# A change to a kernel

A Trainium2 kernel in raw Bass. Each change is traced through the code before it is run; then its result is given, and at the end why.

## The inputs

From the reference program:

~~~python
D_MODEL = 1024
BATCH = 1
SEQ = 256
DEPTH = 2
HEAD_DIM = 64
N_HEADS_SB = 8
N_HEADS_MOBA = 8
W_SB = N_HEADS_SB * HEAD_DIM
W_MOBA = N_HEADS_MOBA * HEAD_DIM
N_BRANCH = 2
IN_COLS = 3 * W_SB + 3 * W_MOBA + N_BRANCH * D_MODEL
SB_Q_BLOCK = 128
MOBA_BLOCK = 256
MOBA_TOPK = 3
MOBA_Q_CHUNK = 16
REL_BUCKETS = 32
REL_MAX_DIST = 128
D_FF = 3584
N_EXPERTS = 8
TOP_K = 2
D_FF_EXPERT = 3584
N_DENSE = (DEPTH + 1) // 2
N_MOE = DEPTH // 2
N_MOD = 6
EPS = 1e-6
NEG_INF = -1e30
kernel_name = 'hybrid_stickbreak_moba_moe_block'
_drawn_inputs = setup_inputs
def setup_inputs(seed: int = 0) -> dict:
    key = jax.random.key(seed)
    ks = jax.random.split(key, 20)
    f32 = jnp.float32
    def w(k, shape, fan_in, mult=1.0):
        return jax.random.normal(k, shape, f32) * (mult * fan_in ** -0.5)
    def gain(k, shape):
        return 1.0 + 0.05 * jax.random.normal(k, shape, f32)
    return {
        'x': jax.random.normal(ks[0], (BATCH, SEQ, D_MODEL), f32),
        'c': jax.random.normal(ks[1], (BATCH, D_MODEL), f32),
        'w_mod': w(ks[2], (DEPTH, D_MODEL, N_MOD * D_MODEL), D_MODEL, 0.5),
        'b_mod': 0.01 * jax.random.normal(ks[3], (DEPTH, N_MOD * D_MODEL), f32),
        'g_mix_pre': gain(ks[4], (DEPTH, D_MODEL)),
        'g_mix_post': gain(ks[5], (DEPTH, D_MODEL)),
        'g_ffn_pre': gain(ks[6], (DEPTH, D_MODEL)),
        'g_ffn_post': gain(ks[7], (DEPTH, D_MODEL)),
        'w_in': w(ks[8], (DEPTH, D_MODEL, IN_COLS), D_MODEL),
        'w_proj_sb': w(ks[9], (DEPTH, W_SB, D_MODEL), W_SB),
        'w_proj_moba': w(ks[10], (DEPTH, W_MOBA, D_MODEL), W_MOBA),
        'w_out': w(ks[11], (DEPTH, D_MODEL, D_MODEL), D_MODEL),
        'rel_bias': 0.5 * jax.random.normal(ks[12], (REL_BUCKETS, N_HEADS_MOBA), f32),
        'w1_dense': w(ks[13], (N_DENSE, D_MODEL, D_FF), D_MODEL),
        'w3_dense': w(ks[14], (N_DENSE, D_MODEL, D_FF), D_MODEL),
        'w2_dense': w(ks[15], (N_DENSE, D_FF, D_MODEL), D_FF),
        'w_router': w(ks[16], (N_MOE, D_MODEL, N_EXPERTS), D_MODEL),
        'w1_moe': w(ks[17], (N_MOE, N_EXPERTS, D_MODEL, D_FF_EXPERT), D_MODEL),
        'w3_moe': w(ks[18], (N_MOE, N_EXPERTS, D_MODEL, D_FF_EXPERT), D_MODEL),
        'w2_moe': w(ks[19], (N_MOE, N_EXPERTS, D_FF_EXPERT, D_MODEL), D_FF_EXPERT),
    }
def setup_inputs(seed=0):
    import zlib
    import numpy as np
    out = dict(_drawn_inputs(seed))
    spreads = {}
    factors = {}
    for name, (base, spread) in spreads.items():
        noise = np.random.default_rng([zlib.crc32(name.encode()), seed]).standard_normal(out[name].shape)
        drawn = base * np.exp(spread * noise) if base else spread * noise
        out[name] = __import__('jax').numpy.asarray(drawn.astype(out[name].dtype))
    for name, factor in factors.items():
        out[name] = (out[name] * factor).astype(out[name].dtype)
    return out
~~~

## The kernel

This version passes the check below. Parts that the changes do not touch are left out, as marked.

~~~python
from contextlib import ExitStack
import concourse.bass as bass
from concourse import mybir
F32 = mybir.dt.float32
F32R = mybir.dt.float32r
I32 = mybir.dt.int32
ALU = mybir.AluOpType
ACT = mybir.ActivationFunctionType
AX = mybir.AxisListType.X
P = 128
D = 1024
KC = D // P
S = 256
C = S // P
DH = 64
HEADS = 8
DEPTH = 2
NB = 512
UNIT = 2048
FF = 3584
FBLK = FF // NB
E = 8
# ... lines 23 to 27 left out
FFN_UNITS = 6 * FBLK
# ... lines 29 to 32 left out
FIRST = 8
# ... lines 34 to 41 left out
FFN_BASE = [0, 2 * FBLK]
# ... lines 43 to 46 left out
def _ring():
# ... lines 48 to 57 left out
    assert next(mods, None) is None
# ... lines 59 to 66 left out
def build(nc, x_d, c_d, mod_units, b_mod, g_rows, pre_units,
          rel_bias, w_router, moe_units, onehot_d, dist_scratch, xn_rows, y_rows, out_d):
    with ExitStack() as ctx:
# ... lines 70 to 90 left out
        qk = sb("qk", [P, 4 * 4 * S])
# ... lines 92 to 94 left out
        hid = qk[:, 0:C * NB].rearrange("p (c n) -> p c n", c=C)
        silu = qk[:, C * NB:2 * C * NB].rearrange("p (c n) -> p c n", c=C)
        rows = qk[:, 2048:3072]
# ... lines 98 to 111 left out
        ident = sb("ident", [P, P])
# ... lines 113 to 159 left out
        bank = [ps[:, i, :] for i in range(8)]
# ... lines 161 to 249 left out
        g_done = sem("g_done")
        gT_done = sem("gT_done")
        gh_done = sem("gh_done")
        gl_done = sem("gl_done")
# ... lines 254 to 267 left out
        gath_done = sem("gath_done")
        tokid_set = sem("tokid_set")
        rows_out = sem("rows_out")
        rows_in = sem("rows_in")
# ... lines 272 to 308 left out
        def wait_at_least(eng, semaphore, value):
            if not isinstance(value, int) or value > 0:
                eng.wait_ge(semaphore, value)
        def split_hi(act, s, r=0, halves=(0, 1)):
# ... lines 313 to 315 left out
            for h in halves:
                part = slice(h * D, (h + 1) * D)
                nc.scalar.activation(whi[:, home(s), part], raw[:, slot(s), part], ACT.Copy).then_inc(hi_done, 1)
        def split_lo(dve, s, r=0, halves=(0, 1)):
            if 0 in halves:
                wait_at_least(dve, unit_used, freed(s, r))
            for h in halves:
                part = slice(h * D, (h + 1) * D)
                dve.wait_ge(hi_done, splits(s, r) * 2 + (h + 1))
                nc.vector.tensor_tensor(wlo[:, home(s), part], raw[:, slot(s), part],
                                        whi[:, home(s), part].bitcast(F32), ALU.subtract).then_inc(lo_done, 1)
# ... lines 327 to 349 left out
        T_BANK = [None, (6, 4), (6, 4), (6, 0)]
# ... lines 351 to 362 left out
        def _(sp):
# ... lines 364 to 369 left out
            for pos, (kind, n) in enumerate(RING):
                if pos >= RAW:
# ... lines 372 to 374 left out
                    elif was == "unit":
# ... lines 376 to 393 left out
            def load_block(item, e, b):
                for j in range(6):
                    load(BLOCK0 + 6 + j, item * FBLK + b, moe_units[e * FFN_UNITS + b * 6 + (4 + j)])
# ... lines 397 to 400 left out
            def load_later_blocks(item, e, p=None):
                for b in range(2):
                    load_block(item, e, b)
                if p is not None:
                    store_rows(p)
                with sp.Fori(2, FBLK - 1) as b:
                    load_block(item, e, b)
            def load_down(item, prev, first):
                for j in range(2):
                    load(BLOCK0 + first + j, item * FBLK, moe_units[prev * FFN_UNITS + (FFN_UNITS - 2 + j)])
            def load_item(item, e, prev, p):
                for j in range(4):
                    load(BLOCK0 + j, item * FBLK, moe_units[e * FFN_UNITS + j])
                load_down(item, prev, 4)
                load_later_blocks(item, e, p)
# ... lines 416 to 424 left out
            last = sp.value_load(ctli[0:1, bass.ds(more + 2, 1)], min_val=0, max_val=E - 1)
            load_down(more + 1, last, 0)
# ... lines 427 to 434 left out
        def _(act):
            def first_norm():
# ... lines 437 to 448 left out
                def quarter(n, done):
                    part = slice(n * NB, (n + 1) * NB)
                    nc.scalar.activation(whi[:, home(0), part], raw[:, slot(0), part], ACT.Copy).then_inc(done, 1)
# ... lines 452 to 470 left out
            def square_y(q, i):
                c, half = divmod(i, 2)
                cols = slice(half * NB, (half + 1) * NB)
                if q == 1:
                    act.wait_ge(yadd_done, 4 * (FBLK - 1) + i + 1)
# ... lines 476 to 553 left out
            def mixer(l):
                base = MIX1 if l else MIX0
                def block_out(i):
# ... lines 557 to 563 left out
                    if l:
                        first = 2 * ((i + 1) % 2)
                    else:
                        first = 2 * i if i < 4 else 2 * (i % 2)
                    src = ps[:, first:first + 2, :]
# ... lines 569 to 572 left out
                    elif j in (2, 5):
# ... lines 574 to 629 left out
                for u in range(MIX_UNITS - 2):
# ... lines 631 to 640 left out
                    elif u < 20 and u % 2 == 1 and (l or u > 8):
# ... lines 642 to 656 left out
            def ffn_silu(n, t, units):
                for c in range(n):
                    act.wait_ge(unit_used, units)
                    wait_at_least(act, g_done, t * n + base_of[n])
                    nc.scalar.activation(silu[:, c, :], bank[c][:], ACT.Silu).then_inc(silu_done, 1)
            def ffn_ghi(n, t, c, out):
                act.wait_ge(gT_done, t * n + (base_of[n] + c + 1))
                nc.scalar.activation(out, bank[6 + c][:].rearrange("p (k t) -> p k t", k=4),
                                     ACT.Copy).then_inc(gh_done, 1)
            base_of = {2: FFN_BASE[0], 1: FFN_BASE[1]}
# ... lines 667 to 698 left out
            for t in range(1, FBLK):
# ... lines 700 to 722 left out
            def tokens(item, half):
                act.wait_ge(gath_done, item * 2 + (half + 1))
# ... lines 725 to 728 left out
            def expert_hi(item, half):
                ks = slice(4 * half, 4 * half + 4)
                act.wait_ge(h32e_done, item * KC + (4 * half + 4 - KC))
# ... lines 732 to 742 left out
            def item(n, p=None):
                if p is None:
# ... lines 745 to 751 left out
                r = n * FBLK
                for b in range(1 if p is None else 0, FBLK):
                    s0 = BLOCK0 + 6 * b
                    for j in range(6):
                        if b == FBLK - 1 and j == 4:
# ... lines 757 to 759 left out
                        if p is None and (b, j) == (1, 2):
                            ffn_ghi(1, 0, 0, expert_hidden(0)[0])
                        if j == 5:
                            ffn_ghi(1, n * FBLK + b, 0, expert_hidden(b)[0])
                        split_hi(act, s0 + j + LEAD, r)
                        if j == 1:
                            ffn_silu(1, n * FBLK + b, number(s0, r) + 2)
                        if (b, j) == (1, 0) and p is not None:
# ... lines 768 to 774 left out
            item(0)
            act.wait_ge(ctl_done, 1)
            more = act.value_load(ctli[0:1, 1:2], min_val=E - 1, max_val=ITEMS - 1)
            with act.Fori(0, more) as p:
                item(p + 1, p)
# ... lines 780 to 787 left out
        def _(dve):
# ... lines 789 to 796 left out
            def first_norm():
# ... lines 798 to 807 left out
                for k in range(KC):
# ... lines 809 to 815 left out
                    def quarter(n, ready, done):
                        part = slice(n * NB, (n + 1) * NB)
                        dve.wait_ge(ready, 1)
                        nc.vector.tensor_tensor(wlo[:, home(0), part], raw[:, slot(0), part],
                                                whi[:, home(0), part].bitcast(F32), ALU.subtract).then_inc(done, 1)
# ... lines 821 to 865 left out
            def gated_y(q, i):
# ... lines 867 to 869 left out
                if q == 1:
                    dve.wait_ge(yadd_done, 4 * (FBLK - 1) + i + 1)
# ... lines 872 to 903 left out
            def last_add(i):
# ... lines 905 to 907 left out
                dve.wait_ge(yadd_done, 4 * (FBLK - 1) + i)
# ... lines 909 to 1067 left out
            def ffn_g(n, t, units):
                for c in range(n):
                    dve.wait_ge(unit_used, units)
                    dve.wait_ge(silu_done, t * n + (base_of[n] + c + 1))
                    wait_at_least(dve, gT_done, t * n + base_of[n])
                    nc.vector.tensor_tensor(hid[:, c, :], silu[:, c, :], bank[(2 if n == 2 else 1) + c][:], ALU.mult)\
                        .then_inc(g_done, 1)
            def ffn_glo(n, t, c, hi, lo):
                dve.wait_ge(gh_done, t * n + (base_of[n] + c + 1))
                nc.vector.tensor_tensor(lo, bank[6 + c][:].rearrange("p (k t) -> p k t", k=4), hi.bitcast(F32),
                                        ALU.subtract).then_inc(gl_done, 1)
# ... lines 1079 to 1091 left out
            base_of = {2: FFN_BASE[0], 1: FFN_BASE[1]}
# ... lines 1093 to 1098 left out
            for whole, part in ((lower, lowerR), (nones[:], nonesR), (upper, upperR), (ones[:], onesR)):
                nc.vector.tensor_copy(part[:], whole).then_inc(onepass, 1)
# ... lines 1101 to 1109 left out
            for c in range(C):
# ... lines 1111 to 1115 left out
                nc.vector.tensor_tensor(hid[:, c, :], silu[:, c, :], bank[2 + c][:], ALU.mult).then_inc(g_done, 1)
# ... lines 1117 to 1119 left out
            for t in range(FBLK - 1):
                s0 = FFN0 + 4 + 6 * t
                for j in range(6):
# ... lines 1123 to 1125 left out
                    if j == 5 and t < FBLK - 2:
# ... lines 1127 to 1133 left out
                if t < FBLK - 2:
# ... lines 1135 to 1178 left out
            def expert_slots(item):
                nc.vector.tensor_copy(cur[:, 0, :], posI[:, :, bass.ds(item, 1)].rearrange("p c o -> p (c o)"))\
                    .then_inc(cur_done, 1)
                dve.wait_ge(cur_done, item + 1)
                slots_of(cur[:, 0, :])
            def expert_lo(item, half):
                ks = slice(4 * half, 4 * half + 4)
                dve.wait_ge(ehi_done, item * 2 + (half + 1))
                nc.vector.tensor_tensor(hlo[:, ks, 0:P], h32e[:, ks, :], hhi[:, ks, 0:P].bitcast(F32), ALU.subtract)\
                    .then_inc(elo_done, 1)
            def first_tokens(half):
                dve.wait_ge(gath_done, half + 1)
# ... lines 1191 to 1252 left out
            def item(n, p=None):
                if p is None:
# ... lines 1255 to 1259 left out
                r = n * FBLK
                for b in range(1 if p is None else 0, FBLK):
                    s0 = BLOCK0 + 6 * b
                    for j in range(6):
                        if b == FBLK - 1 and j == 4:
# ... lines 1265 to 1267 left out
                        if p is None and (b, j) == (1, 2):
                            ffn_glo(1, 0, 0, *expert_hidden(0))
                        if j == 5:
                            ffn_glo(1, n * FBLK + b, 0, *expert_hidden(b))
                        split_lo(dve, s0 + j + LEAD, r)
                        if j == 3:
                            ffn_g(1, n * FBLK + b, number(s0, r) + 4)
                        if p is None and b >= 3 and j < 4:
                            token_rows(4 * (b - 3) + j)
                        if (b, j) == (2, 1):
                            if p is None:
                                dve.wait_ge(gath_done, 2)
# ... lines 1280 to 1283 left out
            item(0)
            dve.wait_ge(ctl_done, 1)
            more = dve.value_load(ctli[0:1, 1:2], min_val=E - 1, max_val=ITEMS - 1)
            with dve.Fori(0, more) as p:
                item(p + 1, p)
# ... lines 1289 to 1329 left out
        def _(pool):
# ... lines 1331 to 1344 left out
            for tile, value in ((ident[:], 0.0), (upper, 1.0), (lower, -1.0)):
# ... lines 1346 to 1353 left out
            select(ident[:], ALU.not_equal, -1, 1, 0, 1.0).then_inc(const, 1)
# ... lines 1355 to 1442 left out
            def fetch(n):
                pool.wait_ge(idx_sb, n + 1)
                pool.wait_ge(gath_done, n * 2 + 2)
                wait_at_least(pool, spare_set, n)
                nc.gpsimd.tensor_tensor(spare[:], tokid[:, 0:1], tokid[:, 1:2], ALU.add).then_inc(spare_set, 1)
                nc.gpsimd.indirect_dma_start(rows, None, xn_rows, bass.IndirectOffsetOnAxis(ap=idx[:, 0:1], axis=0))\
                    .then_inc(rows_in, 16)
# ... lines 1450 to 1473 left out
            def add_rows(c, quarter, s=None):
                if s is not None:
                    pool.wait_ge(unit_used, number(s, more * FBLK) + 1)
# ... lines 1477 to 1479 left out
            last = BLOCK0 + 6 * (FBLK - 2)
# ... lines 1481 to 1487 left out
            add_rows(0, 3, last)
            for quarter in range(4):
                add_rows(1, quarter, last + 2 + 2 * quarter)
            last_norm()
        @block.tensor
        def _(pe):
            def three(out, a_hi, a_lo, b_hi, b_lo, first, last, check=True):
                kw = {} if check else {"skip_group_check": True}
                nc.tensor.matmul(out, a_hi, b_hi, start=first, stop=False, **kw)
                nc.tensor.matmul(out, a_lo, b_hi, start=False, stop=False, **kw)
                return nc.tensor.matmul(out, a_hi, b_lo, start=False, stop=last, **kw)
# ... lines 1499 to 1506 left out
            def transposes(n, c):
                if n < 3:
                    pe.wait_ge(xn_done, C * n + c + 1)
                elif c == 0:
                    pe.wait_ge(x_done, C * 2 + 1)
                rows_of = x if n == 3 else xn
                first = T_BANK[n][c] if n else c
                for half in range(2):
# ... lines 1515 to 1519 left out
                    for k in range(4):
                        kk = 4 * half + k
                        ins = nc.tensor.transpose(bank[first + (half if n else 2 * half)][:, k * P:(k + 1) * P],
                                                  rows_of[:, c, kk * P:(kk + 1) * P], ident[:])
                    ins.then_inc(xT_done, 1)
            def rows_half(s, a_hi, a_lo, kcs, out, first, last, c, between=None):
                w_hi, w_lo = unit(s, NB)
                cs = slice(c * P, (c + 1) * P)
                for k in range(4):
                    if c == 0 and k == 2:
                        rest(s)
                    if k == 2 and between is not None:
                        between()
                    ins = three(out, a_hi[:, kcs + k, cs], a_lo[:, kcs + k, cs], w_hi[:, k, :], w_lo[:, k, :],
                                first and k == 0, last and k == 3)
# ... lines 1535 to 1544 left out
            def phase_start(n, banks, added=0):
                s0 = NEXT[n]
                for c in range(C):
                    for j in range(4):
                        if j == 0:
                            ins = whole_half(n, c, bank[banks[0] + c])
                        else:
# ... lines 1552 to 1557 left out
                            def between():
                                transposes(n, 1)
                            ins = rows_half(s0 + j, hhi, hlo, 4 * (j % 2), bank[banks[j] + c], j == 2, j % 2 == 1, c,
                                            between if (c, j) == (0, 3) else None)
                        if c:
                            ins.then_inc(unit_used, 1)
                        elif n == 1 and j % 2:
                            ins.then_inc(first_up, 1)
            def gate_half(q, out, half):
                pe.wait_ge(gd_done, q + 1)
                for k in range(4):
                    column = gcol[:, 4 * half + k:4 * half + k + 1].broadcast_to([P, P])
                    ins = nc.tensor.transpose(out[:, k * P:(k + 1) * P], column, ident[:])
# ... lines 1571 to 1574 left out
            def mixer(l):
                base = MIX1 if l else MIX0
                def rows_step(s, a_hi, a_lo, kcs, banks, first, last, between=None):
                    w_hi, w_lo = unit(s, NB)
                    for c in range(C):
                        cs = slice(c * P, (c + 1) * P)
                        for k in range(4):
                            if c == 0 and k == 2:
                                rest(s)
                            ins = three(bank[banks[c]][:], a_hi[:, kcs + k, cs], a_lo[:, kcs + k, cs], w_hi[:, k, :],
                                        w_lo[:, k, :], first and k == 0, last and k == 3)
                        if c == 0 and between is not None:
                            between()
                    return ins
                def columns_step(s, kh, b2, between):
                    w_hi, w_lo = unit(s, NB)
                    for cc in range(4):
                        out = bank[b2 + cc // 2][:, (cc % 2) * S:(cc % 2 + 1) * S]
                        cols = slice(cc * P, (cc + 1) * P)
                        for k in range(4):
                            if cc == 0 and k == 2:
                                rest(s)
                            kk = 4 * kh + k
                            ins = three(out, w_hi[:, k, cols], w_lo[:, k, cols], hhi[:, kk, :], hlo[:, kk, :],
                                        kh == 0 and k == 0 and cc % 2 == 0, kh == 1 and k == 3, check=False)
                        if cc == 1:
                            between()
# ... lines 1602 to 1631 left out
                def scores(p):
                    if p == 0:
                        pe.wait_ge(onepass, 2)
                    for s in range(2):
                        z = bank[4 + 2 * (p % 2) + s]
                        rows = slice(s * DH, (s + 1) * DH)
                        b = 0 if p < 4 else 2
                        qT = qkT[rows, b, p % 4, :]
                        kT = qkT[rows, b + 1, p % 4, :]
# ... lines 1641 to 1649 left out
                def arguments(p):
                    for s in range(2):
                        z = bank[4 + 2 * (p % 2) + s]
                        if p < 4:
                            pe.wait_ge(lm_split, 8 * l + 2 * p + s + 1)
                            for part in (lm_hi[:, s, :], lm_lo[:, s, :]):
                                nc.tensor.matmul(z[:, 0:384], lowerR[:], part, start=False, stop=True,
                                                 skip_group_check=True)
                            for part in (lm_hi[:, s, S:384], lm_lo[:, s, S:384]):
                                ins = nc.tensor.matmul(z[:, P:S], nonesR[:], part, start=False, stop=True,
                                                       skip_group_check=True)
                            ins.then_inc(arg_done, 1)
                        else:
                            pe.wait_ge(mo_p, 2 * (8 * l + 2 * (p - 4) + s + 1))
                            nc.tensor.transpose(z[:, 0:P], eb[:, s, S:384], ident[:])
                            nc.tensor.transpose(z[:, P:S], eb[:, s, 0:P], ident[:])
                            nc.tensor.transpose(z[:, S:384], eb[:, s, P:S], ident[:]).then_inc(arg_done, 1)
                def weighted(p):
# ... lines 1668 to 1672 left out
                    for s in range(2):
                        rows = slice(s * DH, (s + 1) * DH)
                        cols = slice((2 * (p % 4) + s) * DH, (2 * (p % 4) + s + 1) * DH)
                        nc.tensor.matmul(out[rows, 0:S], vals[:, p // 4, 0, cols], at_p[:, s, 0:S], start=True, stop=True)
                        ins = nc.tensor.matmul(out[rows, P:S], vals[:, p // 4, 1, cols], at_p[:, s, S:384], start=False,
# ... lines 1678 to 1687 left out
                    if a < 8:
                        pe.wait_ge(blk_evac, BLK * l + NEED[l][a])
                        wait_at_least(pe, olo_done, 8 * l + a - 1 if a >= 2 else 0)
                        scores(a)
                for u in range(4 if l else 0, MIX_UNITS - 3):
                    s = base + u
                    def between():
                        attention(2 * u)
                    if u or l:
                        use(s)
                    if u < FIRST and l == 0:
                        pe.wait_ge(hlo_done, u + 1)
                        first_blocks(u).then_inc(unit_used, 1)
                    elif u < 20:
                        i, kh = divmod(u, 2)
                        j = ORDER[l][i]
                        if l:
                            b2 = 2 * ((i + 1) % 2)
                            if kh == 0:
                                pe.wait_ge(blk_evac, BLK * l + i - 1)
                        else:
                            b2 = 2 * (i % 2)
                            if kh == 0:
                                pe.wait_ge(blk_evac, i - 3 if i < 6 else i - 1)
                        if j in (0, 1, 3, 4):
                            ins = columns_step(s, kh, b2, between)
                        else:
                            ins = rows_step(s, hhi, hlo, 4 * kh, (b2, b2 + 1), kh == 0, kh == 1, between)
                        ins.then_inc(unit_used, 1)
                    elif u < 24:
                        half, branch = divmod(u - 20, 2)
                        if u == 20:
                            pe.wait_ge(blk_evac, BLK * l + 9)
                            pe.wait_ge(olo_done, 8 * l + 4)
                        if u == 21:
                            pe.wait_ge(blk_evac, BLK * (l + 1))
                            pe.wait_ge(olo_done, 8 * l + 8)
                            if l:
                                pe.wait_ge(wsum_done, 1)
                                nc.tensor.matmul(bank[7][:, 0:E], ones[:], wsum[:], start=True, stop=True)\
                                    .then_inc(off_ps, 1)
                        if u == 23:
                            pe.wait_ge(mg_evac, 8 * l + (4 if l else 2))
                        b0 = MERGE_BANK[l][u - 20]
                        rows_step(s, ohi, olo, 4 * branch, (b0, b0 + 1), True, True, between).then_inc(unit_used, 1)
                    else:
                        pe.wait_ge(mlo_done, 4 * l + 2)
                        pe.wait_ge(mg_evac, 8 * l + 4)
                        rows_step(s, hhi, hlo, 0, (2, 3), True, False).then_inc(unit_used, 1)
                    attention(2 * u + 1)
                    if u in (22, 24):
                        half = (u - 22) // 2
                        if l and u == 22:
                            pe.wait_ge(off_sb, 1)
                        for c in range(C):
                            pe.wait_ge(mg_evac, 8 * l + 4 * half + 3 + c)
                            if half:
                                pe.wait_ge(mlo_done, 4 * l + c + 1)
                            for k in range(4):
                                kk = 4 * half + k
                                ins = nc.tensor.transpose(bank[6 + c][:, k * P:(k + 1) * P],
                                                          merged[:, c, kk * P:(kk + 1) * P], ident[:])
                            ins.then_inc(mT_done, 1)
                    if u == 24:
                        gate_rows(2 * l)
                for c in range(C):
                    for u in range(MIX_UNITS - 3, MIX_UNITS):
                        s = base + u
                        kh, half = divmod(u - 24, 2)
                        if c == 0:
                            use(s)
                        if u == 25 and c == 0:
                            pe.wait_ge(mg_evac, 8 * l + 6)
                        if u == 26:
                            pe.wait_ge(mlo_done, 4 * l + 3 + c)
                        def between():
                            transposes(2 * l + 1, 0)
                        ins = rows_half(s, hhi, hlo, 4 * kh, bank[(4 if half else 2) + c], kh == 0, kh == 1, c,
                                        between if (c, u) == (1, MIX_UNITS - 1) else None)
                        if c:
# ... lines 1768 to 1774 stand in the diff
                    cs = slice(c * P, (c + 1) * P)
                    for k in range(4):
                        if c == 0 and k == 2:
# ... lines 1778 to 1784 stand in the diff
                for k in range(4):
                    ins = nc.tensor.transpose(bank[6 + c][:, k * P:(k + 1) * P], hid[:, c, k * P:(k + 1) * P], ident[:])
                ins.then_inc(gT_done, 1)
            def dense_down(t, s, r, b):
                pe.wait_ge(gl_done, t * 2 + 2)
                pe.wait_ge(silu_done, t * 2 + 4)
                pe.wait_ge(yadd_done, t * 4 + 4)
                for part in range(2):
                    use(s + part, r)
                    w_hi, w_lo = unit(s + part, D)
                    for c in (1, 0) if part else (0, 1):
                        for half in range(2):
                            cols = slice(half * NB, (half + 1) * NB)
                            for k in range(2):
                                if k and half == 0:
                                    rest(s + part, r)
                                hk = hidden_half(b).start + 2 * part + k
                                cs = slice(c * P, (c + 1) * P)
                                ins = three(bank[(0 if c else 4) + half][:], ohi[:, hk, cs], olo[:, hk, cs],
                                            w_hi[:, k, cols], w_lo[:, k, cols], part == 0 and k == 0,
                                            part == 1 and k == 1)
                            if part and not (c == 0 and half):
                                ins.then_inc(yp_done, 1)
                            if not part and (c, half) in ((0, 1), (1, 1)):
                                if c:
                                    ins.then_inc(unit_used, 1)
                                hidden_T(2, t + 1, c)
                    if part:
                        ins.then_inc(unit_used, 1)
            def dense_end():
                t = FBLK - 2
                s0 = MIX1 - 4
                def piece(s, c, part, b, half, first, last):
                    w_hi, w_lo = unit(s, D)
                    for k in range(2):
                        if c == 0 and half == 0 and k == 1:
                            rest(s)
                        hk = hidden_half(b).start + 2 * part + k
                        cs = slice(c * P, (c + 1) * P)
                        ins = three(bank[Y_BANK[1][2 * c + half]], ohi[:, hk, cs], olo[:, hk, cs],
                                    w_hi[:, k, half * NB:(half + 1) * NB], w_lo[:, k, half * NB:(half + 1) * NB],
                                    first and k == 0, last and k == 1)
                    return ins
                pe.wait_ge(gl_done, t * 2 + 2)
                pe.wait_ge(silu_done, t * 2 + 4)
                pe.wait_ge(yadd_done, t * 4 + 4)
                use(s0)
                for c in range(C):
                    for half in range(2):
                        ins = piece(s0, c, 0, t, half, True, False)
                    if c:
                        ins.then_inc(unit_used, 1)
                    hidden_T(2, t + 1, c)
                for c in range(C):
                    for n in range(1, 4):
                        if c == 0:
                            use(s0 + n)
                        if n == 2:
                            pe.wait_ge(gl_done, t * 2 + 3 + c)
                        for half in range(2):
                            ins = piece(s0 + n, c, n % 2, t + n // 2, half, False, n == 3)
                            if n == 3 and not (c and half):
                                ins.then_inc(yh_done, 1)
                            if n == 3 and c and half == 0:
# ... lines 1849 to 1855 stand in the diff
                for k in range(2):
                    if k:
                        rest(s, r)
                    kk = 2 * part + k
                    for half in range(2):
# ... lines 1861 to 1866 stand in the diff
            pe.wait_ge(cond_in, 16)
            for half in range(2):
                nc.tensor.matmul(bank[6 + half], ones[0:1, :], gate[0:1, half * NB:(half + 1) * NB], start=True,
                                 stop=True).then_inc(cond_ps, 1)
            pe.wait_ge(rel_in, 32)
            nc.tensor.matmul(bank[5][0:HEADS, 0:DIST], relx, onehot, start=True, stop=True).then_inc(dist_ps, 1)
            pe.wait_ge(const, 8)
            pe.wait_ge(small_in, 16 * 2)
            nc.tensor.transpose(bank[4][:, 0:DEPTH * MODS], rowsM, ident[0:DEPTH * MODS, 0:DEPTH * MODS])\
                .then_inc(cols_ps, 1)
            nc.tensor.transpose(bank[4][:, P:P + 64], rowsB, ident[0:64, 0:64]).then_inc(cols_ps, 1)
            for c in range(C):
                transposes(0, c)
            mixer(0)
            phase_start(1, (0, 0, 2, 2))
            for c in range(C):
                hidden_T(2, 0, c)
            for t in range(FBLK - 1):
                s0 = FFN0 + 4 + 6 * t
                for j in range(6):
                    if j == 0:
                        pe.wait_ge(silu_done, t * 2 + 2)
                        pe.wait_ge(yadd_done, t * 4 + 2)
                    if j == 2:
                        pe.wait_ge(g_done, t * 2 + 2)
                    if j < 4:
                        up(2, s0 + j, 0, j % 2, 2 * (j // 2))
                    if j == 4 and t < FBLK - 2:
                        if t == 3:
                            pe.wait_ge(gate_sb, 4)
                        dense_down(t, s0 + 4, 0, t)
                    if t == 3 and j in (0, 2):
                        if j:
                            pe.wait_ge(gate_sb, 3)
                        gate_half(1, bank[7], j // 2)
            dense_end()
            phase_start(2, (2, 2, 0, 0), 4 * FBLK)
            mixer(1)
            pe.wait_ge(gate_sb, 6)
            def keep_busy(count):
                for i in range(count):
                    nc.tensor.matmul(bank[2][:, 0:P], ones[:], nones[:], start=True, stop=True)
            for c in range(C):
                if c:
                    gate_rows(3)
                    transposes(3, c)
                for k in range(KC):
                    pe.wait_ge(h32b if k >= 4 else h32a, KC * 2 + 4 * c + 4)
                    ins = nc.tensor.matmul(bank[4][:, c * E:(c + 1) * E], h32[:, k, c * P:(c + 1) * P], wrA[:, k, :],
                                           start=k == 0, stop=k == KC - 1)
            ins.then_inc(lg_done, 1)
            keep_busy(7)
            pe.wait_ge(tokid_set, 1)
            pe.wait_ge(mem_done, 1)
            pe.wait_ge(onepass, 4)
            b5 = bank[5]
            nc.tensor.matmul(b5[:, 0:C * E], upperR[:], memR[:].rearrange("p c e -> p (c e)"), start=True, stop=True)
            nc.tensor.matmul(b5[:, E:2 * E], onesR[:], memR[:, 0, :], start=False, stop=True, skip_group_check=True)\
                .then_inc(pos_done, 1)
            nc.tensor.matmul(bank[1][:, 0:E], onesR[:], memR[:, 0, :], start=True, stop=False)
            nc.tensor.matmul(bank[1][:, 0:E], onesR[:], memR[:, 1, :], start=False, stop=True).then_inc(pos_done, 1)
            def gather(item, half):
                pe.wait_ge(gat_done, item * 2 + 2)
                for k in range(4):
                    kk = 4 * half + k
                    for c in range(C):
                        ins = nc.tensor.matmul(bank[2 + 2 * half + k // 2][:, (k % 2) * P:(k % 2 + 1) * P],
                                               xn[:, c, kk * P:(kk + 1) * P], gat[:, c, :], start=c == 0, stop=c == C - 1)
# ... lines 1935 to 1946 stand in the diff
                    ins = nc.tensor.matmul(bank[7][:, S:S + 1], gat[:, c, :], tokid[:, c:c + 1], start=c == 0,
                                           stop=c == C - 1)
                ins.then_inc(idx_ps, 1)
            pe.wait_ge(xn_done, C * 4)
            for half in range(2):
                gather(0, half)
            def item(n, p=None):
                r = n * FBLK
                for b in range(FBLK):
                    t = n * FBLK + b
                    apart = p is None and b == 0
                    s0 = MOE0 if apart else BLOCK0 + 6 * b
                    for j in range(4 if apart else 6):
                        if b == 0 and j < 2:
                            pe.wait_ge(elo_done, n * 2 + (j + 1))
                        if j == 0:
                            pe.wait_ge(silu_done, t + base_of[1])
                        if j == 2:
                            pe.wait_ge(g_done, t + base_of[1])
                            if apart:
                                pe.wait_ge(cnt_sb, 1)
# ... lines 1968 to 1987 stand in the diff
            with pe.Fori(0, more) as p:
                item(p + 1, p)
            r = more * FBLK + FBLK
            pe.wait_ge(gl_done, r + base_of[1])
            g_hi, g_lo = expert_hidden(FBLK - 1)
            for half in range(2):
                cols = slice(half * NB, (half + 1) * NB)
                for j in range(2):
                    if half == 0:
                        use(BLOCK0 + j, r)
                        rest(BLOCK0 + j, r)
                    w_hi, w_lo = unit(BLOCK0 + j, D)
                    for k in range(2):
                        ins = three(bank[4 + half][:], g_hi[:, 2 * j + k, :], g_lo[:, 2 * j + k, :], w_hi[:, k, cols],
                                    w_lo[:, k, cols], False, j == 1 and k == 1, check=False)
                ins.then_inc(drained, 1)
                if half == 0:
                    pe.wait_ge(gat_done, more * 2 + 6)
                    for c in range(C):
                        ins = nc.tensor.transpose(bank[7][:, c * P:(c + 1) * P], gat[:, c, :], ident[:])
                    ins.then_inc(gatT_ps, 1)
            pe.wait_ge(gatT_sb, 1)
            pe.wait_ge(h32e_done, more * KC + KC)
            for half in range(2):
                ks = slice(4 * half, 4 * half + 4)
                pe.wait_ge(yhi_done, half + 1)
                pe.wait_ge(ylo_done, half + 1)
                for c in range(C):
                    out = bank[(0 if c else 2) + half][:].rearrange("p (a n) -> p a n", a=4)
                    nc.tensor.matmul(out, gatT[:, c, :], yhi[:, ks, :], start=True, stop=False)
                    nc.tensor.matmul(out, gatT[:, c, :], ylo[:, ks, :], start=False, stop=True).then_inc(comb_ps, 1)
def _bucket_onehot():
    import numpy as np
    table = np.zeros((BUCKETS + 1, DIST), np.float32)
    exact = BUCKETS // 2
    for i in range(DIST):
        dist = i - (P - 1)
        if dist < 0:
            table[BUCKETS, i] = 1
        elif dist < exact:
            table[dist, i] = 1
        else:
            large = exact + int(np.float32(np.log(np.float32(dist) / np.float32(exact)))
                                / np.float32(np.log(128 / exact)) * np.float32(BUCKETS - exact))
            table[min(large, BUCKETS - 1), i] = 1
    return table
def _tiles(w, rows, cols):
    import numpy as np
    r, n = w.shape
    w = w.reshape(r // rows, rows // P, P, n // cols, cols).transpose(0, 3, 2, 1, 4)
    return np.ascontiguousarray(w.reshape(r // rows, n // cols, P, rows // P * cols))
def _mixer_units(layer, w_in, w_psb, w_pmo, w_out):
    import numpy as np
    if layer:
        order = [2, 6, 0, 1, 3, 4, 5, 7, 8, 9]
        first = _tiles(w_in, 512, NB)[:, order].transpose(1, 0, 2, 3).reshape(-1, P, UNIT)
    else:
        halves = _tiles(w_in[:, UNIT:], 512, NB).transpose(1, 0, 2, 3).reshape(-1, P, UNIT)
        first = np.concatenate([w_in[:, :UNIT].reshape(FIRST, P, UNIT), halves])
    proj = np.stack([_tiles(w_psb, 512, NB)[0], _tiles(w_pmo, 512, NB)[0]], axis=1).reshape(-1, P, UNIT)
    return np.concatenate([first, proj, _tiles(w_out, 512, NB).reshape(-1, P, UNIT)])
def _ffn_units(w1, w3, w2):
    import numpy as np
    up1, up3, down = _tiles(w1, 512, NB), _tiles(w3, 512, NB), _tiles(w2, 256, D)[:, 0]
    units = []
    for b in range(FBLK + 1):
        if b < FBLK:
            units += [up1[0, b], up1[1, b], up3[0, b], up3[1, b]]
        if b:
            units += [down[2 * b - 2], down[2 * b - 1]]
    return np.stack(units)
def _layout(inputs):
    import numpy as np
    w_mod = inputs["w_mod"]
    columns = w_mod.transpose(0, 2, 1).reshape(DEPTH * MODS, P, D)
    mods = np.stack([np.concatenate([columns[m], columns[n]], axis=1) for m, n in MOD_COLUMNS])
    mixers = [_mixer_units(layer, *(inputs[k][layer] for k in ("w_in", "w_proj_sb", "w_proj_moba", "w_out")))
              for layer in range(DEPTH)]
    dense = _ffn_units(*(inputs[k][0] for k in ("w1_dense", "w3_dense", "w2_dense")))
    moe = np.concatenate([_ffn_units(*(inputs[k][0, e] for k in ("w1_moe", "w3_moe", "w2_moe"))) for e in range(E)])
# ... lines 2068 to 2075 left out
def kernel(**inputs):
# ... lines 2077 to 2087 left out
    rows = nc.dram_tensor("xn_rows", (S, D), F32, kind="Internal").ap()
    sums = nc.dram_tensor("y_rows", (ITEMS * P, D), F32, kind="Internal").ap()
    build(nc, *args, scratch, rows, sums, out)
    r = run(nc, [arrays], core_ids=[0])
    return r.results[0]["out_0"]
~~~

## The check

Each version is built for the chip and then run in the instruction-level simulator with its race detector on. The run must end, and the outputs must be finite and agree with the reference within bounds. A version can fail by a data race, a semaphore race, a deadlock, NaN or inf, wrong values, a read of memory that it has not written, or a refusal by the build. The simulator fills memory that was never written with NaN and refuses most reads of bytes that still belong to an earlier tile.

## Change 1, to the kernel above

~~~diff
--- before.py
+++ after.py
@@ -1768,7 +1768,7 @@
                             ins.then_inc(unit_used, 1)
                         elif u > 25:
                             ins.then_inc(yh_done, 1)
-            def up(n, s, r, kh, banks):
+            def up(n, s, r, kh, banks, between=None):
                 use(s, r)
                 w_hi, w_lo = unit(s, NB)
                 for c in range(n):
@@ -1778,7 +1778,16 @@
                             rest(s, r)
                         ins = three(bank[banks + c][:], hhi[:, 4 * kh + k, cs], hlo[:, 4 * kh + k, cs], w_hi[:, k, :],
                                     w_lo[:, k, :], kh == 0 and k == 0, kh == 1 and k == 3)
+                    if between is not None:
+                        between(k)
                 ins.then_inc(unit_used, 1)
+            def hidden_one(t, k):
+                if k == 0:
+                    pe.wait_ge(g_done, t + (base_of[1] + 1))
+                    wait_at_least(pe, gl_done, t + base_of[1])
+                ins = nc.tensor.transpose(bank[6][:, k * P:(k + 1) * P], hid[:, 0, k * P:(k + 1) * P], ident[:])
+                if k == 3:
+                    ins.then_inc(gT_done, 1)
             def hidden_T(n, t, c):
                 pe.wait_ge(g_done, t * n + (base_of[n] + c + 1))
                 wait_at_least(pe, gl_done, t * n + (base_of[n] + c - (n - 1)))
@@ -1849,7 +1858,7 @@
                                 transposes(2, 0)
                         if c:
                             ins.then_inc(unit_used, 1)
-            def expert_down(s, r, part, b, first=False, last=False):
+            def expert_down(s, r, part, b, first=False, last=False, between=None):
                 use(s, r)
                 w_hi, w_lo = unit(s, D)
                 g_hi, g_lo = expert_hidden(b)
@@ -1861,6 +1870,8 @@
                         cols = slice(half * NB, (half + 1) * NB)
                         ins = three(bank[4 + half][:], g_hi[:, kk, :], g_lo[:, kk, :], w_hi[:, k, cols],
                                     w_lo[:, k, cols], first and k == 0, last and k == 1, check=False)
+                        if between is not None:
+                            between(2 * k + half)
                 ins.then_inc(unit_used, 1)
             base_of = {2: FFN_BASE[0], 1: FFN_BASE[1]}
             pe.wait_ge(ones_set, 1)
@@ -1935,12 +1946,13 @@
                     if k == 1:
                         ins.then_inc(gpair_done, 1)
                 ins.then_inc(gath_done, 1)
-            def rows_T(item, half):
-                pe.wait_ge(rows_in, item * 16)
-                for k in range(4):
-                    kk = 4 * half + k
-                    ins = nc.tensor.transpose(bank[2 + half][:, k * P:(k + 1) * P], rows[:, kk * P:(kk + 1) * P], ident[:])
-                ins.then_inc(gath_done, 1)
+            def row_one(item, half, k):
+                if k == 0:
+                    pe.wait_ge(rows_in, item * 16)
+                kk = 4 * half + k
+                ins = nc.tensor.transpose(bank[2 + half][:, k * P:(k + 1) * P], rows[:, kk * P:(kk + 1) * P], ident[:])
+                if k == 3:
+                    ins.then_inc(gath_done, 1)
             def slot_tokens(n):
                 pe.wait_ge(gat_done, n * 2 + 4)
                 for c in range(C):
@@ -1968,20 +1980,22 @@
                         if p is None and (b, j) == (1, 2):
                             pe.wait_ge(gate_sb, 8)
                             hidden_T(1, 0, 0)
+                        def between(k):
+                            if j == 3:
+                                row_one(n + 1, b - 4, k)
+                            elif not apart:
+                                hidden_one(t, k)
                         if j < 4:
-                            up(1, s0 + j, r, j % 2, j // 2)
+                            up(1, s0 + j, r, j % 2, j // 2, between if b in (4, 5) and j == 3 else None)
                         if (b, j) == (3, 0):
                             slot_tokens(n)
-                        if b in (4, 5) and j == 2:
-                            rows_T(n + 1, b - 4)
                         if j == 4:
                             pe.wait_ge(gl_done, t + base_of[1])
                             if b == 1 and p is not None:
                                 pe.wait_ge(yrow_done, p * 2 + 2)
                         if j >= 4:
-                            expert_down(s0 + j, r, j - 4, b - 1 if b else FBLK - 1, (b, j) == (1, 4), (b, j) == (0, 5))
-                        if j == 4:
-                            hidden_T(1, t, 0)
+                            expert_down(s0 + j, r, j - 4, b - 1 if b else FBLK - 1, (b, j) == (1, 4), (b, j) == (0, 5),
+                                        between if j == 5 else None)
             item(0)
             pe.wait_ge(ctl_done, 1)
             more = pe.value_load(ctli[0:1, 1:2], min_val=E - 1, max_val=ITEMS - 1)
~~~

### Trace

1. The hunks, in order.
- `up` gains `between=None` and calls `between(k)` after each `three`. It writes `bank[banks + c]`, and `unit_used` still increments on `ins`.
- New `hidden_one(t, k)`: one fp32 transpose of `hid[:, 0, k*P:(k+1)*P]` into `bank[6]`, waiting on `g_done` and `gl_done` at k=0 and incrementing `gT_done` at k=3.
- `expert_down` gains `between`, called with `2 * k + half` after each `three` into `bank[4 + half]`.
- `rows_T` becomes `row_one(item, half, k)`: `rows` into `bank[2 + half]`, with `rows_in` and `gath_done`.
- In `item`, the row transposes move from after j=2 into j=3 for b=4 and 5. The hidden transposes move from after j=4 into j=5.

2. Counts for `up`. With n=1, the c loop runs once and k runs over 0..3. For (b, j) = (4, 3), `between` gives `row_one(n + 1, 0, 0..3)`; for (5, 3) it gives `row_one(n + 1, 1, 0..3)`. `kk` takes 0..3 and then 4..7, so all 1024 columns of `rows` are transposed. `gath_done` rises once per half, two per item as before. Blocks other than 4 and 5 receive `None`.

3. Counts for `expert_down`. k in 0..1 and half in 0..1 give 0, 1, 2, 3 in program order (k outer, half inner). The wait is emitted at 0 and the increment at 3. All four 128-column pieces of `hid` are covered, as `hidden_T` does for c=0.

4. Does every t get exactly one `gT_done`? In `item(0)`, b=0 is `apart`, and `range(4 if apart else 6)` has no j=5. Its t=0 is covered by `hidden_T(1, 0, 0)` at (1, 2). Then (1, 5) gives t=1, and so on to (6, 5) with t=6. In `item(p + 1, p)`, b=0 is not apart, so t=7(p+1) comes at (0, 5). The total is one per t, matching `t * n + (base_of[n] + c + 1)` in `ffn_ghi`. With `FFN_BASE[1]` = 14, t=1 waits for `g_done` 16 and `gl_done` 15, which are the values `hidden_T(1, 1, 0)` used (c - (n-1) = 0).

5. The closure reads `j`, `b`, `t`, `n` and `apart` when called. It is called inside the same trip of the Python loops, so none is stale. At j=5 the `elif not apart` branch is true. `base_of` is assigned before the first call.

6. Does `unit_used` land on the wrong instruction? `between` returns nothing and assigns only its own local `ins`. The outer `ins` is still the last matmul of `three`. The increment now fires before the final transpose, which is issued after that matmul. The question is who used `unit_used` to know that the transposes were over. `ffn_g`, which overwrites `hid`, waits on `gT_done` at t + 14. `fetch(n)`, which overwrites `rows`, waits on `gath_done` at `n * 2 + 2`. `ffn_ghi` reads bank 6 after `gT_done`, and `ffn_glo` follows through `gh_done`. `tokens` waits on `gath_done`. None of these leans on `unit_used`.

7. Bank 6 rewrite. The k=0 transpose waits for `gl_done` at t + 14. That count means the subtraction for t-1 has finished reading bank 6, and that subtraction itself waits for ACT's `gh_done`. For t=1 this is 15, reached by `ffn_glo(1, 0, 0, ...)` at DVE's (1, 2). The PE stream is in order for k=1..3. No overlap with a reader.

8. Accumulation bits. During j=5, banks 4 and 5 hold open groups that run from (1, 4) to (0, 5) of the next item. The transposes go to bank 6. During j=3, bank 1 (`j // 2` = 1) is open with kh=1, and the transposes go to banks 2 and 3. The Trainium skill's PSUM page says that a `first_mm` clears only the bank holding its output, so neither sum is disturbed. A group kept open across transposes to another bank already occurs in `rows_half` with its `between`.

9. Weights in the array: each of the three products in `three` names its own stationary operand, and so does each transpose. A transpose between products leaves no operand assumed loaded. The operands are fp32 data with `ident`, the same as those of `hidden_T`.

10. Deadlock at j=5. PE now finishes the transposes only after `use(s0 + 5)` and, before the k=1 products, `rest(s0 + 5)`. ACT at j=5 runs `ffn_ghi` first and then `split_hi(s0 + 5 + LEAD)`. DVE runs `ffn_glo` and then `split_lo(s0 + 5 + LEAD)`. The unit s0+5 was split at trip 5 - LEAD, which precedes the blocked trip if LEAD is at least 1. `LEAD` is in omitted lines; its use as a lookahead of splits, with ACT starting from `home(0)` separately, agrees with a positive number. With LEAD=0 this would hang, but the old j=5 also needs a look: there PE published gT before unit 5, so the old order does not prove LEAD.

11. Correction to the doubt in step 10: other printed lines bound LEAD. At j=1 ACT performs `split_hi(s0 + 1 + LEAD)` before `ffn_silu` waiting for `number(s0, r) + 2`. At j=3 DVE performs `split_lo(s0 + 3 + LEAD)` before `ffn_g` at +4. Those close for a LEAD of 0 too, so they do not settle it. The `apart` block does help: both loops start `item(0)` at b=1, j=0 with unit BLOCK0 + 6 + LEAD, in a kernel whose name for the offset is a lead. The value itself remains unprinted.

12. The `g_done` wait inside unit s0+5. DVE signals it after `split_lo(s0 + 3 + LEAD)`, `unit_used` at s0+3, and `silu_done`. PE has published s0+3, and now s0+4 too, before this wait. More PE progress precedes the wait than before, so DVE can only be freer. `pe.wait_ge(gl_done, t + base_of[1])` at j=4 concerns t-1, whose transposes came in the preceding block or, for t=1, at (1, 2) of the same block. No cycle there.

13. Deadlock at j=3. `gath_done` now needs hi and lo of unit s0+3 of blocks 4 and 5. A cycle would require ACT or DVE to wait for `gath_done` of item n+1 ahead of splitting that unit. The calls of `tokens` inside ACT's `item` are in omitted lines, and so are some on DVE. The printed DVE wait at (2, 1) is `gath_done` 2, for item 0, already met by `gather(0, half)`. The printed lines show no cycle.

14. Rows timing: for item n+1, PE waits `rows_in` at (n+1)*16, reached by `fetch(n)`. That needs `idx_sb` n+1, fed by `slot_tokens(n)` at (3, 0), still before (4, 3). The wait is merely later. `rows` spans qk columns 2048:3072, while `hid` and `silu` end at column 2048, so the interleaved reads do not alias them.

15. Does `ffn_ghi` overwrite hidden halves that PE still reads in j=5? It writes `expert_hidden(b)` after `gT_done`, while PE reads `expert_hidden(b - 1)`, or block 6 at b=0. The k=3 transpose now comes after all j=5 products in PE order. By the Trainium skill's TensorE page, matmuls complete in program order, so `gT_done` implies those reads are over. The change strengthens this ordering.

16. Weighing. The riskiest new access is the transpose series into bank 6 inside the open sums of banks 4 and 5. It is closed by `wait_at_least(pe, gl_done, t + base_of[1])` and by the separate banks. The remaining doubt is a hang through the unprinted `LEAD` or the unprinted `tokens` calls. No fault is established, and the forecast is that the version passes.

Verdict before the run: it passes the check (chance of passing: 86 in 100).

### Result

The version failed with a data race.

~~~text
RaceCondition: Single-core race (core 0)
READ(qk) without proper synchronization with prior op WRITE(qk) that updates rows_in to 16, but this READ only waited on rows_in >= 0. The prior op is SDMA packets on SWDGE queue 0 (qPoolDynamic) engines 0,1,2,3,4,5,6,7,8,9,10,11,12,13,14,15 (#0 on engine 0).
Prior Instruction I-5293 :  PL DMACopy out=[dt.float32@qk_set+2048:[[4096, 128], [1, 1024]]] in=[dt.float32@xn_rows_set:[[1024, 256], [1, 1024]], dt.uint32@idx_set:[[1, 128], [1, 1]], R[Pool_last_index_5291]] queue=qPoolDynamic mode=Copy oob_is_err=True cce_op=AluOpType.bypass single_packet=False ant_dge_precooked=False  update:S[rows_in]+=16
Current Instruction I-9492 :  PE Matmult out=[dt.float32@ps_set+1408:[[4096, 128], [1, 128]]] in=[dt.float32@ident_set:[[128, 128], [1, 128]], dt.float32@qk_set+2432:[[4096, 128], [1, 128]]] start_tensor_calc=True stop_tensor_calc=True is_transpose=True tile_size=(128, 128) tile_position=(0, 0)  update:S[gath_done]++1
~~~

## Trying a fix

The message's read is a PE transpose of `rows` at qk+2432, which is 2048+3*128, into ps+1408, which is 2*512+3*128, updating `gath_done`. That is `row_one(1, 0, 3)`. It races with the gather `fetch(0)` that raises `rows_in` to 16. Its wait sits under `k == 0`, yet the read waited only for 0. In `up` the added `if between is not None:` stands level with `for k in range(4):`, so with n=1 `between(k)` runs once, after the loop, with k=3. The wait and pieces 0, 1 and 2 are never emitted. Steps 1 and 2 misread this. The repair must call `between` once per k, inside the k loop. A wait at k=3 alone would leave three pieces untransposed. In `expert_down` the call already stands in the inner loop.

~~~diff
--- before.py
+++ after.py
@@ -1779,6 +1779,6 @@
                         ins = three(bank[banks + c][:], hhi[:, 4 * kh + k, cs], hlo[:, 4 * kh + k, cs], w_hi[:, k, :],
                                     w_lo[:, k, :], kh == 0 and k == 0, kh == 1 and k == 3)
-                    if between is not None:
-                        between(k)
+                        if between is not None:
+                            between(k)
                 ins.then_inc(unit_used, 1)
             def hidden_one(t, k):
~~~

`row_one` now receives 0, 1, 2, 3: the `rows_in` wait precedes every read of `rows`, all four pieces reach banks 2 and 3, and `gath_done` still rises once per half. The new risk is a hang, since PE waits for `rows_in` inside unit s0+3, but more units are published there than at the old place. `hidden_one` waits inside unit s0+5, which likely is split already. Omitted readers of banks 2 and 3 leave some doubt. Chance of passing: 88 in 100.

The patched version passed the check.

The run confirms that calling the hook at every k removes the race and that no hang or wrong value was hidden behind it; the patched version was not run on a chip. The patch cures the fault and keeps both interleavings. The forecast's "more units are published there" is false: the old place and the k=0 call both follow s0+2's publication, before s0+3's. Its "likely is split already" guesses at `LEAD`.

## Why change 1 failed

The Trainium skill's DMA page gives the rule: data has landed only once the full increment has arrived, so a wait for that count must come before the first read. Before the change, `rows_T` placed its `rows_in` wait ahead of its own loop of four transposes, so no caller could skip it.

A chip would be harmed too. Apart from timing, `gath_done` would announce a half with three of its four 128-column pieces never transposed, so wrong values are likely (not run).

The trace in hindsight. Step 2 went wrong. It states that "`between` gives `row_one(n + 1, 0, 0..3)`", and step 1 already says that the hook comes "after each `three`". Both assume the nesting, although the diff prints `if between is not None:` one level shallower than `ins = three(...)`.

Step 14's "PE waits `rows_in` at (n+1)*16" rests on a call with k=0 that `up` never makes, so it is false as well. Step 2's claim that all 1024 columns are transposed is also false: only 256 are. Step 16 therefore ranked the bank 6 transposes riskiest although the row hook was unguarded. Step 12 is wrong on a smaller point: its "now s0+4 too" is not new, because the old `hidden_T(1, t, 0)` also followed `expert_down` of s0+4, so `unit_used` stands at the same count at the `g_done` wait as before and DVE is no freer. Step 3 is right for `expert_down`, and that contrast was printed in the same diff. The patched version passed, so the hangs that steps 10 and 16 feared did not occur in the check.

To carry over. When a change adds a per-step callback to a loop, compare the call's indentation with the loop body and list the exact argument values. Then confirm that the value guarding the wait (here k == 0) is among them, separately for each function that takes the callback.
